# A change to a kernel

A Trainium2 kernel in raw Bass. Each change is traced through the code before it is run; then its result is given, and at the end why.

## The inputs

From the reference program:

~~~python
D_MODEL = 1024
BATCH = 1
SEQ = 512
DEPTH = 2
D_MIX = D_MODEL
SSD_HEADS = 8
SSD_HEAD_DIM = 64
SSD_WIDTH = SSD_HEADS * SSD_HEAD_DIM
SSD_GROUPS = 2
SSD_STATE = 128
SSD_CONV = 4
SSD_CHUNK = 128
SSD_CONV_DIM = SSD_WIDTH + 2 * SSD_GROUPS * SSD_STATE
MLA_HEADS = 4
MLA_Q_LORA = 256
MLA_KV_LORA = 128
MLA_NOPE = 64
MLA_ROPE = 32
MLA_V = 64
MLA_QK = MLA_NOPE + MLA_ROPE
MLA_WIDTH = MLA_HEADS * MLA_V
ROPE_BASE = 10000.0
MOBA_HEADS = 4
MOBA_HEAD_DIM = 64
MOBA_WIDTH = MOBA_HEADS * MOBA_HEAD_DIM
MOBA_BLOCK = 256
MOBA_TOPK = 3
Q_BLOCK = 128
REL_BUCKETS = 32
REL_MAX_DIST = 128
N_EXPERTS = 16
N_EXPERT_GROUPS = 4
EXPERTS_PER_GROUP = N_EXPERTS // N_EXPERT_GROUPS
TOPK_GROUPS = 1
TOPK_EXPERTS = 2
D_EXPERT = 512
EPS = 1e-6
IN_SIZES = (SSD_WIDTH, SSD_CONV_DIM, SSD_HEADS, MLA_Q_LORA, MLA_KV_LORA, MLA_ROPE, MOBA_WIDTH, MOBA_WIDTH, MOBA_WIDTH)
N_IN = sum(IN_SIZES)
kernel_name = "hybrid_ssd_mla_moba_moe_block"
~~~

The reference program's inputs, by name, type and shape:

~~~text
x: float32 [1, 512, 1024]
c: float32 [1, 1024]
ada_w: float32 [2, 1024, 6144]
ada_b: float32 [2, 6144]
norm_mix_g: float32 [2, 1024]
norm_ffn_g: float32 [2, 1024]
w_in: float32 [2, 1024, 2728]
ssd_conv_w: float32 [2, 4, 1024]
ssd_conv_b: float32 [2, 1024]
ssd_dt_bias: float32 [2, 8]
ssd_a_log: float32 [2, 8]
ssd_d: float32 [2, 8]
ssd_norm_g: float32 [2, 512]
mla_q_norm_g: float32 [2, 256]
mla_w_uq: float32 [2, 256, 384]
mla_kv_norm_g: float32 [2, 128]
mla_w_ukv: float32 [2, 128, 512]
mla_q_gain: float32 [2, 96]
mla_k_gain: float32 [2, 96]
mla_out_g: float32 [2, 256]
moba_q_gain: float32 [2, 64]
moba_k_gain: float32 [2, 64]
moba_out_g: float32 [2, 256]
rel_bias: float32 [32, 4]
w_out: float32 [2, 1024, 1024]
router_w: float32 [1024, 16]
router_bias: float32 [16]
moe_w_gate: float32 [2, 16, 1024, 512]
moe_w_up: float32 [2, 16, 1024, 512]
moe_w_down: float32 [2, 16, 512, 1024]
~~~

## The kernel

This version passes the check below. Parts that the changes do not touch are left out, as marked.

~~~python
from contextlib import ExitStack
import numpy as np
import concourse.bass as bass
from concourse import mybir
F32 = mybir.dt.float32
F32R = mybir.dt.float32r
I32 = mybir.dt.int32
ACT = mybir.ActivationFunctionType
ALU = mybir.AluOpType
AX = mybir.AxisListType
P = 128
S, D, DEPTH = 512, 1024, 2
T = S // P
# ... lines 14 to 20 left out
NT = 24
# ... lines 22 to 75 left out
        self.eng, self.sem, self.n = eng, sem, 0
# ... lines 77 to 80 left out
def trunk(nc, A, out, cpack, bucket_oh, relv, hf_rows, y_rows, mod_rows):
    ctx = ExitStack()
    address = {}
    def sb(name, shape, dt=F32):
        address[name] = -(-nc.sbuf_base // 32) * 32
        return ctx.enter_context(nc.sbuf_tensor(name, shape, dt))
    sems = []
    def sem(name):
        sems.append(ctx.enter_context(nc.semaphore(name)))
        return sems[-1]
# ... lines 91 to 104 left out
    pos_i = sb("pos_i", [P, 2, T], I32)
# ... lines 106 to 170 left out
    chosen = view(0, 2 * T, D)
# ... lines 172 to 189 left out
    IN_ORDER = (3, 1, 2, 0, 4, 5)
    yL = view(6816, KD, S, of=work_r)
    out_hi = [biasm_r[:, :, :].rearrange("p a b -> p (a b)")] + [view(n, 2048, of=work_r) for n in (17600, 12288, 14336)]
    def hi_chunk(j, k):
        _, a0, _, buf = next(h for h in hi_parts if h[0] == j and h[1] <= k < h[2])
# ... lines 195 to 261 left out
    zero_wr = sem("further_rows_zeroed")
# ... lines 263 to 299 left out
    bm_cp = sem("b_rows_and_cb_copied")
    xde_dn = sem("xdt_done")
    seg_dn = sem("decay_difference_done")
    seg_ex = sem("decay_exponential_done")
    m_dn = sem("ssd_scores_done")
    yd_ps = sem("y_diag_in_psum")
    yo_ps = sem("y_off_in_psum")
    yo_used = sem("y_off_scaled")
    st_ps = sem("state_in_psum")
    h_dn = sem("state_updated")
    xd_dn = sem("skip_product_done")
    y_dn = sem("ssd_chunk_done")
    ysq = sem("ssd_squares_summed")
    xrs = sem("x_rstd_done")
    crs = sem("latent_rstd_done")
    yrs = sem("mixer_rstd_done")
    hss = sem("head_squares_summed")
    hrs = sem("head_rstd_done")
    qkv_ps = sem("mla_qkv_in_psum")
    qkv_ev = sem("mla_qkv_copied")
    kr_dn = sem("rope_done")
    stg = sem("head_staged")
    qk_ps = sem("qk_transposed")
    q_sb = sem("q_columns_out")
    k_sb = sem("k_columns_out")
    s_ps = sem("scores_in_psum")
    s_sb = sem("scores_biased_and_max")
    p_dn = sem("probs_done")
    pt_ps = sem("probs_transposed")
    pt_ev = sem("probs_columns_out")
    pv_ps = sem("pv_in_psum")
    o_dn = sem("head_output_done")
    yss = sem("mixer_squares_summed")
    yn = sem("mixer_normed")
    yn_ssd = sem("ssd_and_moba_normed")
    yc_ps = sem("mixer_transposed")
    yc_hi = sem("mixer_columns_high_out")
    yc_ev = sem("mixer_columns_out")
    out_w_hi = sem("w_out_high_done")
    out_w_lo = sem("w_out_low_done")
    hf_wr = sem("ffn_rows_stored")
    rt_ps = sem("router_in_psum")
    rt_ex = sem("router_exp_done")
    rt_rows = sem("router_rows_in_psum")
    both_dn = sem("choice_done")
    cmp_dn = sem("comparisons_done")
    rk_ps = sem("ranks_in_psum")
    pos_dn = sem("positions_done")
    sel_dn = sem("slot_selectors_done")
    tab_ps = sem("slot_table_in_psum")
    tab_sb = sem("slot_table_out")
    gat = [sem(f"tokens_gathered{n}") for n in range(2)]
    xt_ps = sem("expert_tokens_transposed")
    xt_ev = sem("expert_tokens_columns_out")
    xl_dn = sem("expert_tokens_low_done")
    w_hi = sem("weights_high_done")
    w_lo = sem("weights_low_done")
    d_hi = sem("down_weights_high_done")
    d_lo = sem("down_weights_low_done")
    hl_lo = sem("hidden_columns_low_done")
    gu_ps = sem("gate_up_in_psum")
    sil = sem("gate_silu_done")
    hid_dn = sem("hidden_done")
    ht_ps = sem("hidden_transposed")
    ht_ev = sem("hidden_columns_out")
    y_ps = sem("expert_out_in_psum")
    y_ev = sem("expert_out_scaled")
    yw = [sem(f"expert_out_stored{n}") for n in range(2)]
    turn = sem("further_tile_turn")
    ov_w = sem("further_weights_loaded")
    ov_g = sem("further_tokens_gathered")
    ov_xp = sem("further_tokens_transposed")
    ov_xe = sem("further_tokens_out")
    ov_gu = sem("further_gate_up_in_psum")
    ov_si = sem("further_silu_done")
    ov_hd = sem("further_hidden_done")
    ov_hp = sem("further_hidden_transposed")
    ov_he = sem("further_hidden_out")
    ov_yp = sem("further_out_in_psum")
    ov_ye = sem("further_out_scaled")
# ... lines 380 to 390 stand in the diff
        src = A["ada_w"][0:1, :, 512 * b:512 * b + 512].rearrange("l (k p) n -> p (l k) n", p=P)
        sp.dma_start(start_bufs[b].rearrange("p (k n) -> p k n", k=KD), src).then_inc(first_ada_ld[b], 16)
    def load_first_in(sp, layer):
        b, w = IN_ORDER[0], min(512, NIN - 512 * IN_ORDER[0])
        src = A["w_in"][bass.ds(layer, 1), :, 512 * b:512 * b + w].rearrange("l (k p) n -> p (l k) n", p=P)
        sp.dma_start(slots[1][:, 0:KD * w].rearrange("p (k n) -> p k n", k=KD), src
                     ).then_inc(next_in0, 16)
    def load_mix_gain(sp, layer):
        sp.dma_start(gain[:], A["norm_mix_g"][bass.ds(layer, 1)].broadcast_to([P, D])).then_inc(next_g, 16)
    first_raw, first_lo = slots[1], slots_r[1]
    first_hi = view(8192, 4096, of=work_r)
    def first_in_hi(a):
        a.wait_ge(next_in0, 16)
        for half in range(2):
            cols = slice(2048 * half, 2048 * half + 2048)
            a.activation(first_hi[:, cols], first_raw[:, cols], ACT.Copy).then_inc(in_w_hi, 1)
    def first_in_lo(v, half, highs):
        cols = slice(2048 * half, 2048 * half + 2048)
        v.wait_ge(in_w_hi, highs + half + 1)
        v.tensor_tensor(first_lo[:, cols], first_raw[:, cols], first_hi[:, cols].bitcast(F32), ALU.subtract
                        ).then_inc(in_w_lo, 1)
    def mix_gain(v):
        v.wait_ge(next_g, 16)
        v.scalar_tensor_tensor(mod[:, D:2 * D], mod[:, D:2 * D], 1.0, gain[:], ALU.add, ALU.mult)
    start_acc = [view(16384 + 512 * j, 512) for j in range(2)]
    one_hot = work[0:33, 12288:12932]
    bias_rows = view(13312, MH, 640)
    with nc.Block() as block:
        @block.sync
        def _(sp):
            sp.dma_start(cst[:], cpack).then_inc(par, 16)
            sp.dma_start(one_hot, bucket_oh).then_inc(slot_ld[2], 16)
            sp.dma_start(prow[0:KD, :], A["c"].rearrange("a (k p) -> (a k) p", p=P)).then_inc(modb_ld, 16)
            first_ada(sp, 0)
            first_ada(sp, 1)
            sp.dma_start(sml[0:32, 0:4], A["rel_bias"]).then_inc(gain_ld, 16)
            sp.dma_start(mod[:, 0:2 * D], A["ada_b"][0:1, 0:2 * D].broadcast_to([P, 2 * D])).then_inc(next_b, 16)
            first_ada(sp, 2)
            first_ada(sp, 3)
            load_mix_gain(sp, 0)
            load_first_in(sp, 0)
            sp.dma_start(x[:], A["x"].rearrange("a (t p) d -> p (a t) d", p=P)).then_inc(slot_ld[0], 16)
            sp.dma_start(rw[:], A["router_w"].rearrange("(p k) e -> p k e", p=P)).then_inc(slot_ld[0], 16)
            sp.dma_start(rbias[:], A["router_bias"].rearrange("(a e) -> a e", a=1).broadcast_to([P, NE])
                         ).then_inc(slot_ld[0], 16)
            sp.wait_ge(ach, 6)
            sp.dma_start(relv, bias_rows).then_inc(slot_ld[1], 16)
            sp.wait_ge(slot_ld[1], 16)
            sp.wait_ge(slot_ld[0], 48)
        @block.tensor
        def _(pe):
            def first_ada_block(b, bank):
                pe.wait_ge(first_ada_ld[b], 16)
                w = start_bufs[b].rearrange("p (k n) -> p k n", k=KD)
                for k in range(KD):
                    mm = pe.matmul(ps[bank][:, :], csil[:, k:k + 1].to_broadcast([P, P]), w[:, k, :],
                                   start=k == 0, stop=k == KD - 1)
                mm.then_inc(ada_ps, 1)
            def first_ada_total(j, bank):
                pe.wait_ge(ada_sm, KD * (j + 1))
                pe.matmul(ps[bank][:, :], ones, start_acc[j], start=True, stop=True).then_inc(ada_ps, 1)
            pe.wait_ge(par, 16)
            pe.wait_ge(modb_ld, 16)
            pe.transpose(ps[5][:, 0:KD], prow[0:KD, :], cst[0:KD, C_ID:C_ID + KD]).then_inc(acc_ps, 1)
            pe.wait_ge(ach, 1)
            first_ada_block(0, 6)
            pe.wait_ge(gain_ld, 16)
            pe.wait_ge(vch, 1)
            for h in range(MH):
                w = sml[0:33, h:h + 1].to_broadcast([33, P])
                pe.matmul(ps[h][:, :], w, one_hot[:, 0:512], start=True, stop=True)
                pe.matmul(ps[4][:, P * h:P * h + P], w, one_hot[:, 512:640], start=True, stop=True).then_inc(acc_ps, 1)
            first_ada_total(0, 7)
            first_ada_block(2, 5)
            pe.wait_ge(ach, 3)
            first_ada_total(1, 0)
        @block.vector
        def _(v):
            def first_ada_sum(j, b):
                acc, w = start_acc[j], start_bufs[b].rearrange("p (k n) -> p k n", k=KD)
                v.wait_ge(first_ada_ld[b], 16)
                for k in range(KD):
                    if k:
                        v.wait_ge(ada_sm, KD * j + k)
                        ins = v.scalar_tensor_tensor(acc, w[:, k, :], csil[:, k:k + 1], acc, ALU.mult, ALU.add)
                    else:
                        ins = v.tensor_scalar(acc, w[:, 0, :], csil[:, 0:1], None, ALU.mult)
                    ins.then_inc(ada_sm, 1)
            def first_ada_out(n, b, bank):
                v.wait_ge(ada_ps, n + 1)
                m_ = mod[:, 512 * b:512 * b + 512]
                v.tensor_tensor(m_, ps[bank][:, :], m_, ALU.add).then_inc(g_used, 1)
            v.wait_ge(slot_ld[2], 16)
            v.wait_ge(gain_ld, 16)
            v.tensor_copy(sml[32:33, 0:4], work[32:33, 12928:12932]).then_inc(vch, 1)
            v.wait_ge(par, 16)
            v.tensor_copy(ident16, ident)
            v.tensor_copy(negt16, negt)
            v.wait_ge(ach, 1)
            first_ada_sum(0, 1)
            v.wait_ge(next_b, 16)
            first_ada_out(0, 0, 6)
            first_ada_out(1, 1, 7)
            first_ada_sum(1, 3)
            first_ada_out(2, 2, 5)
            first_ada_out(3, 3, 0)
            v.wait_ge(g_used, 4)
            mix_gain(v)
            first_in_lo(v, 0, 0)
            first_in_lo(v, 1, 0)
        @block.scalar
        def _(a):
            a.wait_ge(acc_ps, 1)
            a.activation(csil[:], ps[5][:, 0:KD], ACT.Silu).then_inc(ach, 1)
            for h in range(MH):
                a.wait_ge(acc_ps, h + 2)
                a.activation(bias_rows[:, h, 0:512], ps[h][:, :], ACT.Copy).then_inc(ach, 1)
            a.activation(bias_rows[:, :, 512:640], ps[4][:, :].rearrange("p (h n) -> p h n", h=MH), ACT.Copy
                         ).then_inc(ach, 1)
            first_in_hi(a)
    nc.all_engine_barrier(sems_to_clear=all_sems)
# ... lines 512 to 570 left out
    with nc.Fori(0, DEPTH) as L:
        def at_layer(ap, names="a n"):
            return ap[bass.ds(L, 1)]
        with nc.Block() as block:
            def load_in(engine, i):
                b, w = IN_ORDER[i], in_width[IN_ORDER[i]]
                src = A["w_in"][bass.ds(L, 1), :, 512 * b:512 * b + w].rearrange("l (k p) n -> p (l k) n", p=P)
                engine.dma_start(slots[RING["in", b]][:, 0:KD * w].rearrange("p (k n) -> p k n", k=KD), src
                                 ).then_inc(slot_ld[RING["in", b]], 16)
            @block.sync
            def _(sp):
                def load_out(b):
                    sp.wait_ge(*read_by_pe("in", IN_ORDER[4 + b]))
                    src = A["w_out"][bass.ds(L, 1), :, 512 * b:512 * b + 512].rearrange("l (k p) n -> p (l k) n", p=P)
                    sp.dma_start(slots[RING["out", b]].rearrange("p (k n) -> p k n", k=KD), src
                                 ).then_inc(slot_ld[RING["out", b]], 16)
                def load_mla():
                    slot, loaded = slots[RING["mla", 0]], slot_ld[RING["mla", 0]]
                    src = A["mla_w_uq"][bass.ds(L, 1)].rearrange("l (k p) n -> p (l k) n", p=P)
                    sp.dma_start(slot[:, 0:768].rearrange("p (k n) -> p k n", k=2), src).then_inc(loaded, 16)
                    src = A["mla_w_ukv"][bass.ds(L, 1)].rearrange("l p n -> p (l n)")
                    sp.dma_start(slot[:, 768:1280], src).then_inc(loaded, 16)
                def load_ada(m, half):
                    layer, b = ada_block(m, L)
                    buf, loaded, _ = ada_piece(m, half)
                    src = A["ada_w"][bass.ds(layer, 1), 512 * half:512 * half + 512, 512 * b:512 * b + 512]
                    sp.dma_start(buf.rearrange("p (k n) -> p k n", k=4), src.rearrange("l (k p) n -> p (l k) n", p=P)
                                 ).then_inc(loaded, 16)
                def load_ada_bias(j, loaded):
                    layer, b = ada_block(4 * j, L)
                    src = A["ada_b"][bass.ds(layer, 1), 512 * b:512 * b + 2048].rearrange("l (r n) -> (l r) n", r=4)
                    sp.dma_start(ada_rows(j)[0:P:32, :], src).then_inc(loaded, 16)
                def load_bias(n):
                    src = bass.AP(tensor=relv.tensor, offset=relv.offset + 640 * 2 * n + P - 1,
# ... lines 605 to 607 left out
                rows = [(A["ssd_conv_w"][bass.ds(L, 1)].rearrange("l k (f p) -> (l k f) p", p=P), 0, 32, P),
                        (A["ssd_conv_b"][bass.ds(L, 1)].rearrange("l (f p) -> (l f) p", p=P), 32, 8, P),
                        (A["mla_q_norm_g"][bass.ds(L, 1)].rearrange("l (f p) -> (l f) p", p=P), 40, 2, P),
                        (A["mla_kv_norm_g"][bass.ds(L, 1)].rearrange("l (f p) -> (l f) p", p=P), 42, 1, P),
                        (A["ssd_norm_g"][bass.ds(L, 1)].rearrange("l (f p) -> (l f) p", p=P), 43, 4, P),
                        (A["mla_out_g"][bass.ds(L, 1)].rearrange("l (f p) -> (l f) p", p=P), 47, 2, P),
                        (A["moba_out_g"][bass.ds(L, 1)].rearrange("l (f p) -> (l f) p", p=P), 49, 2, P),
                        (A["mla_q_gain"][bass.ds(L, 1)], 51, 1, DQ), (A["mla_k_gain"][bass.ds(L, 1)], 52, 1, DQ),
                        (A["moba_q_gain"][bass.ds(L, 1)], 53, 1, HP), (A["moba_k_gain"][bass.ds(L, 1)], 54, 1, HP)]
                for src, r0, nr, w in rows:
                    sp.dma_start(prow[r0:r0 + nr, 0:w], src).then_inc(par, 16)
                for n, name in enumerate(("ssd_dt_bias", "ssd_a_log", "ssd_d")):
                    sp.dma_start(hpar[:, n, :], A[name][bass.ds(L, 1)].broadcast_to([P, NH])).then_inc(par, 16)
# ... lines 621 to 655 left out
                sp.dma_start(mod[:, 2 * D:4 * D], mod_rows[bass.ds(L, 1), 2 * D:4 * D].broadcast_to([P, 2 * D])
                             ).then_inc(modb_ld, 16)
                sp.wait_ge(pv_ps, 8 * T)
                sp.dma_start(mod[:, 4 * D:], mod_rows[bass.ds(L, 1), 4 * D:].broadcast_to([P, 2 * D])).then_inc(modb_ld, 16)
# ... lines 660 to 662 left out
                def load_expert(n, j, number):
                    w, k = ((w_gate, KD), (w_up, KD), (w_down, 4))[j]
                    sp.dma_start(slots[n].rearrange("p (k n) -> p k n", k=k),
                                 w[bass.ds(L * NE + number, 1)].rearrange("o p k n -> p (o k) n")
# ... lines 667 to 670 left out
                sp.dma_start(gain[:], A["norm_ffn_g"][bass.ds(L, 1)].broadcast_to([P, D])).then_inc(gain_ld, 16)
# ... lines 672 to 698 left out
                load_first_in(sp, (L + 1) % DEPTH)
                sp.dma_start(mod[:, 0:2 * D], mod_rows[bass.ds(L + 1, 1), 0:2 * D].broadcast_to([P, 2 * D])
                             ).then_inc(next_b, 16)
                sp.wait_ge(y_ps, 2 * (NTL - 1))
                load_mix_gain(sp, (L + 1) % DEPTH)
                sp.wait_ge(next_b, 16)
                nov = sp.value_load(ctl[0:1, 0:1], min_val=0, max_val=NOV)
                with sp.If(nov > 1):
                    with sp.Fori(0, NOV - 1) as i:
                        with sp.If(nov > i + 1):
                            sp.wait_ge(turn, i + 1)
                            eid = sp.value_load(ctl[0:1, bass.ds(i + 2, 1)], min_val=0, max_val=NE - 1)
                            for j, (w, k) in enumerate(((w_gate, KD), (w_up, KD), (w_down, 4))):
                                sp.dma_start(FURTHER[j].rearrange("p (k n) -> p k n", k=k),
                                             w[bass.ds(L * NE + eid, 1)].rearrange("o p k n -> p (o k) n")
                                             ).then_inc(ov_w, 16)
            @block.tensor
            def _(pe):
# ... lines 717 to 752 left out
                def keep_warm(count):
                    for _ in range(count):
# ... lines 755 to 758 left out
                for i, b in enumerate(IN_ORDER):
                    wd = in_width[b]
                    w_parts = [in_part(b, half) for half in range(2)]
                    for t in range(T):
# ... lines 763 to 766 left out
                        for k in range(KD):
# ... lines 768 to 771 left out
                            _, lo, hi = (ap.rearrange("p (k n) -> p k n", k=4)[:, k % 4, :] for ap in w_parts[k // 4])
# ... lines 773 to 1019 left out
                def out_products(b, t, ks, opens=False, closes=False):
                    n = group_no[("out", b, t)]
                    for k in ks:
                        if t == 0 and k % 4 in (0, 2):
                            pe.wait_ge(out_w_lo, 2 * b + k // 4 + 1)
                        _, lo, hi = (ap.rearrange("p (k n) -> p k n", k=4)[:, k % 4, :] for ap in out_part(b, k // 4))
# ... lines 1026 to 1084 left out
                def gate_up(e, odd, first=False):
                    pe.wait_ge(xl_dn, 2 * e + 2)
                    if not first:
# ... lines 1088 to 1102 left out
                def down(e, odd, first=False):
# ... lines 1104 to 1106 left out
                    if not first:
# ... lines 1108 to 1126 left out
                gate_up(0, 0, first=True)
                turn_x(1, 1)
                turn_h(0)
                for e in range(1, NTL):
# ... lines 1131 to 1133 left out
                    down(e - 1, (e - 1) % 2, first=e == 1)
# ... lines 1135 to 1141 left out
                with pe.If(nov > 1):
                    pe.wait_ge(y_ev, 2 * NTL)
                    with pe.Fori(0, NOV - 1) as i:
                        with pe.If(nov > i + 1):
# ... lines 1146 to 1178 left out
            @block.scalar
            def _(a):
# ... lines 1181 to 1187 left out
                def in_weights_hi(i):
                    if i:
                        a.wait_ge(*in_loaded(IN_ORDER[i]))
                    for half in range(2):
                        raw, _, hi = in_part(IN_ORDER[i], half)
# ... lines 1193 to 1328 left out
                def out_weights_hi(b, half):
                    if half == 0:
                        a.wait_ge(*out_loaded(b))
                    raw, _, hi = out_part(b, half)
# ... lines 1333 to 1410 left out
                def weights_hi(e, odd, parts, first=False):
                    for m in parts:
                        j, k0, k1, buf = hi_parts[m]
                        if m % 2 == 0:
                            a.wait_ge(*expert_loaded(e, odd, j))
                            if not first:
# ... lines 1417 to 1419 left out
                for t in range(T):
# ... lines 1421 to 1423 left out
                    if t == T - 2:
                        weights_hi(0, 0, (0,), first=True)
# ... lines 1426 to 1431 left out
                weights_hi(0, 0, (1, 2, 3), first=True)
# ... lines 1433 to 1437 left out
                def silu(e, first=False):
                    a.wait_ge(gu_ps, 2 * e + 1)
                    if not first:
# ... lines 1441 to 1455 left out
                def expert_turn(e, odd, first=False):
                    silu(e, first)
# ... lines 1458 to 1463 left out
                for e in range(NTL - 1):
                    expert_turn(e, e % 2, first=e == 0)
# ... lines 1466 to 1472 left out
                with a.If(nov > 1):
                    with a.Fori(0, NOV - 1) as i:
                        with a.If(nov > i + 1):
# ... lines 1476 to 1483 left out
            @block.vector
            def _(v):
# ... lines 1486 to 1541 left out
                def mixer_rows(combine):
                    g_ = mod[:, D:2 * D]
                    def chosen_added(t, j):
                        if combine:
                            if j == 0:
                                v.wait_ge(cg[t], 32)
                            else:
                                v.wait_ge(vch, step.n)
                            ins = v.scalar_tensor_tensor(x[:, t, :], chosen[:, 2 * t + j, :], w12[:, j, t:t + 1],
# ... lines 1551 to 1600 left out
                with v.If(L > 0):
                    mixer_rows(True)
                vch1 = step.n
                with v.If(L < 1):
# ... lines 1605 to 1947 left out
                v.tensor_copy(pos_i[:].rearrange("p a t -> p (a t)"), pf).then_inc(pos_dn, 1)
# ... lines 1949 to 1968 left out
                def hidden(e, first=False):
                    v.wait_ge(sil, e + 1)
                    v.wait_ge(gu_ps, 2 * e + 2)
                    if not first:
                        v.wait_ge(ht_ps, e)
                    v.tensor_tensor(hid, ps[1][:, :], sg, ALU.mult).then_inc(hid_dn, 1)
                def y_out(e, odd, first=False, halves=(0, 1)):
                    if not first:
# ... lines 1977 to 1980 left out
                                        gf[:, 512 * b:512 * b + 512], ALU.mult).then_inc(y_ev, 1)
                def x_low(e):
                    for j in range(2):
                        v.wait_ge(xt_ev, 2 * e + (1 + j))
                        v.tensor_tensor(xeL[:, 4 * j:4 * j + 4, :], ps[2 + j][:, :].rearrange("p (k n) -> p k n", k=4),
                                        xeT_r[:, 4 * j:4 * j + 4, :].bitcast(F32),
                                        ALU.subtract).then_inc(xl_dn, 1)
                def expert_turn(e, odd, first=False):
                    weights_lo(e + 1, 1 - odd, (0, 1))
                    hidden(e, first)
                    x_low(e + 1)
                    weights_lo(e + 1, 1 - odd, (2, 3))
                def hidden_low(e):
                    v.wait_ge(ht_ev, e + 1)
                    v.tensor_tensor(hT_lo, ps[4][:, :].rearrange("p (k n) -> p k n", k=4), hT_r.bitcast(F32),
                                    ALU.subtract).then_inc(hl_lo, 1)
                def down_lo(e, odd, parts=(0, 1, 2)):
                    for m in parts:
                        k0, k1, buf = down_high(e)[m]
                        v.wait_ge(d_hi, 3 * e + (m + 1))
                        cols = slice(1024 * k0, 1024 * k1)
                        v.tensor_tensor(slots_r[3 * odd + 2][:, cols], slots[3 * odd + 2][:, cols], buf.bitcast(F32),
                                        ALU.subtract).then_inc(d_lo, 1)
                weights_lo(0, 0, (1,))
                x_low(0)
                weights_lo(0, 0, (2, 3))
                for e in range(NTL - 1):
                    expert_turn(e, e % 2, first=e == 0)
                    if e:
                        y_out(e - 1, (e - 1) % 2, first=e <= 2)
                    hidden_low(e)
                    down_lo(e, e % 2)
                v.wait_ge(pos_dn, 2)
                nov = v.value_load(ctl[0:1, 0:1], min_val=0, max_val=NOV)
                def slot_tokens(n):
                    v.tensor_tensor(over_hot, bc(cst[:, C_IOTA:C_IOTA + P].unsqueeze(1), T, P),
                                    bc(over_tok[:, n, :].unsqueeze(2), T, P), ALU.is_equal)
                def add_by_token(n, b, t):
                    x_ = x[:, t, 512 * b:512 * b + 512]
                    return v.scalar_tensor_tensor(x_, ps[2 * t + b][:, :], over_w[:, t, n:n + 1], x_, ALU.mult, ALU.add)
                hidden(NTL - 1)
                v.wait_ge(hid_dn, NTL)
                slot_tokens(0)
                down_lo(NTL - 1, (NTL - 1) % 2, (0, 1))
                y_out(NTL - 2, (NTL - 2) % 2)
                down_lo(NTL - 1, (NTL - 1) % 2, (2,))
                hidden_low(NTL - 1)
                e = NTL - 1
                first_in_lo(v, 0, 2 * (len(IN_ORDER) - 1))
                y_out(e, e % 2, halves=(0,))
                first_in_lo(v, 1, 2 * (len(IN_ORDER) - 1))
                y_out(e, e % 2, halves=(1,))
                v.wait_ge(next_b, 16)
                mix_gain(v)
                with v.If(nov > 1):
                    for n in range(1, NOV):
                        with v.If(nov > n):
                            for b in range(2):
                                for t in range(T):
                                    v.wait_ge(cb_ps, 2 * T * (n - 1) + T * b + t + 1)
                                    ins = add_by_token(n - 1, b, t)
                            ins.then_inc(ov_x, 1)
                            v.wait_ge(ov_si, n)
                            v.tensor_tensor(hid, ps[1][:, :], sg, ALU.mult).then_inc(ov_hd, 1)
                            v.wait_ge(ov_hd, n)
                            slot_tokens(n)
                            v.wait_ge(ov_x, n)
                            v.tensor_copy(over_w[:, :, 0:1], over_w[:, :, n:n + 1])
                            v.wait_ge(ov_yp, n)
                            v.tensor_tensor(ysb[:, 0, 0:512], ps[6][:, :], gf[:, 0:512], ALU.mult)
                            v.tensor_tensor(ysb[:, 0, 512:1024], ps[7][:, :], gf[:, 512:1024], ALU.mult).then_inc(ov_ye, 1)
                            v.wait_ge(cb_ps, 2 * T * (n + 1))
                for b in range(2):
                    for t in range(T):
                        v.wait_ge(cb_ps, T * b + t + 1)
                        add_by_token(0, b, t)
            @block.gpsimd
            def _(g):
                step = Counted(g, gch)
                def rstd(dst, src, width, done):
# ... lines 2061 to 2072 stand in the diff
                step(g.memset(zeros, 0.0))
                y3_ = y_rows.rearrange("(p n) d -> p n d", n=NT)[:, NE:NT, :]
                g.dma_start(y3_.rearrange("p n (b m) -> p (n b) m", b=2),
                            zeros.unsqueeze(1).to_broadcast([P, 2 * (NT - NE), 512])).then_inc(zero_wr, 16)
                def store_ada_rows(j):
                    layer, b = (L, 4 + 4 * j) if j < 2 else (L + 1, 0)
                    g.wait_ge(ada_row, 4 * (j + 1))
                    dst = mod_rows[bass.ds(layer, 1), 512 * b:512 * b + 2048].rearrange("l (r n) -> (l r) n", r=4)
                    g.dma_start(dst, ada_rows(j)[0:P:32, :]).then_inc(row_st[j], 16)
                store_ada_rows(0)
                g.wait_ge(c_ss, 2 * T)
                rstd(rs_c[:, 0:4], ss_c[:, 0:4], 256, crs)
                rstd(rs_c[:, 4:8], ss_c[:, 4:8], 128, crs)
                g.wait_ge(hss, 1)
                rstd(rs_h[:, 32:64], ss_h[:, 32:64], HP, hrs)
                def skip(c):
                    g.wait_ge(xs_cp, c + 1)
                    if c > 0:
                        g.wait_ge(y_dn, c)
                    else:
                        g.wait_ge(h_ps, 2 * T)
                        g.wait_ge(par, 14 * 16)
                    g.tensor_tensor(xd.rearrange("p (h n) -> p h n", h=NH), xs[:, c % 2, :].rearrange("p (h n) -> p h n", h=NH),
                                    hpar[:, 2, :].unsqueeze(2).to_broadcast([P, NH, HP]), ALU.mult).then_inc(xd_dn, 1)
                kr = proj[:, :, KR0:KR0 + DR]
                def times_rstd(dst, src, rstd_, n):
                    return g.tensor_tensor(dst, src, rstd_.to_broadcast([P, T, n]), ALU.mult)
                def stage(h):
                    if h in (2, 3, 6, 7):
                        g.wait_ge(qk_ps, 2 * h - 2)
                    q3, k3 = staged(h)
                    hd = HEADS[h]
                    hh = hd % MH
                    c0 = 0 if hd < MH else 32
                    rq = rs_h[:, c0:c0 + 16].rearrange("p (t h) -> p t h", t=T)[:, :, hh:hh + 1]
                    rk_ = rs_h[:, c0 + 16:c0 + 32].rearrange("p (t h) -> p t h", t=T)[:, :, hh:hh + 1]
                    if hd < MH:
                        if hd == 0:
                            g.wait_ge(hrs, 2)
                        step(times_rstd(q3, qrow[:, :, DQ * hh:DQ * hh + DQ], rq, DQ))
                        step(times_rstd(k3[:, :, 0:DN], kv[:, :, 128 * hh:128 * hh + DN], rk_, DN))
                        times_rstd(k3[:, :, DN:DQ], kr, rk_, DR).then_inc(stg, 1)
                    else:
                        step(times_rstd(q3[:, :, 0:HP], proj[:, :, MQ0 + HP * hh:MQ0 + HP * hh + HP], rq, HP))
                        times_rstd(k3[:, :, 0:HP], proj[:, :, MK0 + HP * hh:MK0 + HP * hh + HP], rk_, HP).then_inc(stg, 1)
                    g.wait_ge(stg, h + 1)
                def y_norm(c, gr):
                    y_ = proj[:, c, 256 * gr:256 * gr + 256]
                    g.tensor_scalar(y_, y_, rs_y[:, 2 * c + gr:2 * c + gr + 1], None, ALU.mult).then_inc(yn_ssd, 1)
                    g.wait_ge(yn_ssd, 2 * c + gr + 1)
                cos = cst[:, C_COS:C_COS + 64].rearrange("p (t n) -> p t n", t=T)
                sin = cst[:, C_SIN:C_SIN + 64].rearrange("p (t n) -> p t n", t=T)
                def rope(h):
                    src = qrow[:, :, DQ * h + DN:DQ * h + DQ] if h < MH else proj[:, :, KR0:KR0 + DR]
                    x1, x2 = src[:, :, 0:16], src[:, :, 16:32]
                    ta, tb, tc, td = (rtmp[:, k, 64 * h:64 * h + 64].rearrange("p (t n) -> p t n", t=T) for k in range(4))
                    g.tensor_tensor(ta, x1, cos, ALU.mult).then_inc(gch, 1)
                    g.tensor_tensor(tb, x2, sin, ALU.mult).then_inc(gch, 1)
                    g.tensor_tensor(tc, x1, sin, ALU.mult).then_inc(gch, 1)
                    g.tensor_tensor(td, x2, cos, ALU.mult).then_inc(gch, 1)
                    step.n += 4
                    g.wait_ge(gch, step.n)
                    step(g.tensor_tensor(x1, ta, tb, ALU.subtract))
                    ins = g.tensor_tensor(x2, tc, td, ALU.add)
                    if h < MH:
                        step(ins)
                    else:
                        ins.then_inc(kr_dn, 1)
                g.wait_ge(hrs, 1)
                g.wait_ge(*ada_added(NEARLY - 2, 1))
                stage(0)
                store_ada_rows(1)
                skip(0)
                stage(1)
                g.wait_ge(qkv_ev, 2 * T)
                rope(0)
                rope(1)
                skip(1)
                rope(2)
                rope(3)
                rope(4)
                stage(2)
                skip(2)
                g.wait_ge(hss, 2)
                rstd(rs_h[:, 0:32], ss_h[:, 0:32], DQ, hrs)
                stage(3)
                skip(3)
                stage(4)
                g.wait_ge(y_dn, T)
                stage(5)
                g.wait_ge(ysq, 8)
                rstd(rs_y[:, 0:8], ss_y[:, 0:8], 256, yrs)
                g.wait_ge(yrs, 1)
                for n in range(4):
                    y_norm(n // 2, n % 2)
                stage(6)
                for n in range(4, 8):
                    y_norm(n // 2, n % 2)
                stage(7)
                g.wait_ge(yss, T)
                rstd(rs_y[:, 12:16], ss_y[:, 12:16], 256, yrs)
                g.wait_ge(yrs, 2)
                for t in range(T):
                    y_ = proj[:, t, MQ0:MQ0 + 256]
                    g.tensor_scalar(y_, y_, rs_y[:, 12 + t:13 + t], None, ALU.mult).then_inc(yn_ssd, 1)
                g.wait_ge(yss, 2 * T)
                rstd(rs_y[:, 8:12], ss_y[:, 8:12], 256, yrs)
                store_ada_rows(2)
                hf = hf_rows.rearrange("(t p) d -> t p d", p=P)
                for t in range(T):
                    g.wait_ge(xss, T + t + 1)
                    rstd(rs_x[:, t:t + 1], ss_x[:, t:t + 1], D, xrs)
                    g.wait_ge(hrow_dn, T + 2 * (t + 1))
                    g.dma_start(hf[t], h_row(T, t)).then_inc(hf_wr, 16)
                g.wait_ge(hf_wr, 16 * T)
                g.wait_ge(tab_sb, 1)
                def gather(dst, col, sem_):
                    g.indirect_dma_start(out=dst, out_offset=None, in_=hf_rows,
                                         in_offset=bass.IndirectOffsetOnAxis(ap=col, axis=0)).then_inc(sem_, 16)
                yv = y_rows.rearrange("(p n) d -> n p d", n=NT)
                for e in range(NE + 4):
                    if e < NTL:
                        if e >= 2:
                            g.wait_ge(xt_ps, 2 * e - 2)
                        if e == NE:
                            g.wait_ge(tab_sb, 2)
                        gather(xg[:, e % 2, :], slot_idx[:, e:e + 1], gat[e % 2])
                    if e >= 4:
                        g.wait_ge(y_ev, 2 * (e - 4) + 2)
                        g.dma_start(yv[e - 4], ysb[:, e % 2, :]).then_inc(yw[e % 2], 16)
                g.wait_ge(pos_dn, 2)
                nov = g.value_load(ctl[0:1, 0:1], min_val=0, max_val=NOV)
                g.wait_ge(row_st[2], 16)
                g.wait_ge(xt_ev, 2 * NTL)
                g.wait_ge(gu_ps, 2 * (NTL - 1))
                with g.If(nov > 1):
                    g.wait_ge(y_ps, 2 * NTL)
                    g.memset(turn_mark[:], 0).then_inc(turn, 1)
                    for i in range(1, NOV):
                        with g.If(nov > i):
                            gather(xg[:, 1, :], slot_idx[:, NE + i:NE + i + 1], ov_g)
                            g.wait_ge(ov_ye, i)
# ... lines 2215 to 2225 stand in the diff
                v.wait_ge(cg[t], 32)
                v.scalar_tensor_tensor(x[:, t, :], chosen[:, 2 * t, :], w12[:, 0, t:t + 1], x[:, t, :], ALU.mult, ALU.add
                                       ).then_inc(vch, 1)
                v.wait_ge(vch, t + 1)
                v.scalar_tensor_tensor(x[:, t, :], chosen[:, 2 * t + 1, :], w12[:, 1, t:t + 1], x[:, t, :],
                                       ALU.mult, ALU.add).then_inc(cdn, 1)
        @block.sync
        def _(sp):
            for t in range(T):
                sp.wait_ge(cdn, t + 1)
                sp.dma_start(out[0, P * t:P * t + P, :], x[:, t, :]).then_inc(par, 16)
            sp.wait_ge(par, 16 * T)
    ctx.close()
_INS = ["x", "c", "ada_w", "ada_b", "norm_mix_g", "norm_ffn_g", "w_in", "ssd_conv_w", "ssd_conv_b", "ssd_dt_bias",
        "ssd_a_log", "ssd_d", "ssd_norm_g", "mla_q_norm_g", "mla_w_uq", "mla_kv_norm_g", "mla_w_ukv", "mla_q_gain",
        "mla_k_gain", "mla_out_g", "moba_q_gain", "moba_k_gain", "moba_out_g", "rel_bias", "w_out", "router_w",
        "router_bias", "moe_w_gate", "moe_w_up", "moe_w_down"]
def kernel(**inputs):
    import concourse.bacc as _bacc
    from concourse.bass_utils import run_bass_kernel_spmd as _run
    nc = _bacc.Bacc("TRN2", target_bir_lowering=False, num_devices=1)
    arrays, aps = {}, {}
    for name in _INS:
        a = np.ascontiguousarray(inputs[name])
        arrays[f"in_{name}"] = a
        aps[name] = nc.dram_tensor(f"in_{name}", a.shape, mybir.dt.from_np(a.dtype), kind="ExternalInput").ap()
    cpack, bucket_oh = shape_constants()
    arrays["shape_constants"], arrays["bucket_one_hot"] = cpack, bucket_oh
    cp = nc.dram_tensor("shape_constants", cpack.shape, F32, kind="ExternalInput").ap()
    bo = nc.dram_tensor("bucket_one_hot", bucket_oh.shape, F32, kind="ExternalInput").ap()
    out = nc.dram_tensor("out", (1, S, D), F32, kind="ExternalOutput").ap()
    relv = nc.dram_tensor("bias_by_distance", (P, MH, 640), F32, kind="Internal").ap()
    hf_rows = nc.dram_tensor("ffn_rows", (S, D), F32, kind="Internal").ap()
    y_rows = nc.dram_tensor("expert_rows", (P * NT, D), F32, kind="Internal").ap()
    mod_rows = nc.dram_tensor("modulation_rows", (DEPTH + 1, 6 * D), F32, kind="Internal").ap()
    trunk(nc, aps, out, cp, bo, relv, hf_rows, y_rows, mod_rows)
    r = _run(nc, [arrays], core_ids=[0])
    return r.results[0]["out"]
~~~

## The check

Each version is built for the chip and then run in the instruction-level simulator with its race detector on. The run must end, and the outputs must be finite and agree with the reference within bounds. A version can fail by a data race, a semaphore race, a deadlock, NaN or inf, wrong values, a read of memory that it has not written, or a refusal by the build. The simulator fills memory that was never written with NaN and refuses most reads of bytes that still belong to an earlier tile.

## Change 1, to the kernel above

~~~diff
--- before.py
+++ after.py
@@ -380,11 +380,10 @@
     ov_x = sem("further_tiles_added")
     cb_ps = sem("over_tile_by_token_in_psum")
     cdn = sem("token_tile_combined")
+    cg = [sem(f"choices_gathered{n}") for n in range(T)]
     first, last = sems[0].num, sems[-1].num
     assert last - first == len(sems) - 1
-    cg = [sem(f"choices_gathered{n}") for n in range(T)]
-    all_sems = range(first, sems[-1].num + 1)
-    assert all_sems[-1] - first == len(sems) - 1
+    all_sems = range(first, last + 1)
     start_bufs = [slots[3], slots[4], actT[:, :, :].rearrange("p a b -> p (a b)"), slots[2]]
     FURTHER = (slots[0], actT[:, :, :].rearrange("p a b -> p (a b)"), slots[2])
     def first_ada(sp, b):
@@ -2061,12 +2060,14 @@
                     step(g.tensor_scalar(dst, src, 1.0 / width, EPS, ALU.mult, ALU.add))
                     g.tensor_tensor(dst, dst, cst[:, C_HALF:C_HALF + 1].to_broadcast(list(dst.shape)), ALU.pow
                                     ).then_inc(done, 1)
-                def gather_chosen():
+                def gather_chosen(t, j):
+                    g.indirect_dma_start(out=chosen[:, 2 * t + j, :], out_offset=None, in_=y_rows,
+                                         in_offset=bass.IndirectOffsetOnAxis(ap=pos_i[:, j, t:t + 1], axis=0)
+                                         ).then_inc(cg[t], 16)
+                with g.If(L > 0):
                     for t in range(T):
                         for j in range(2):
-                            g.indirect_dma_start(out=chosen[:, 2 * t + j, :], out_offset=None, in_=y_rows,
-                                                 in_offset=bass.IndirectOffsetOnAxis(ap=pos_i[:, j, t:t + 1], axis=0)
-                                                 ).then_inc(cg[t], 16)
+                            gather_chosen(t, j)
                 for t in range(T):
                     g.wait_ge(xss, t + 1)
                     rstd(rs_x[:, t:t + 1], ss_x[:, t:t + 1], D, xrs)
@@ -2215,11 +2216,15 @@
                             g.memset(turn_mark[:], 0).then_inc(turn, 1)
                 g.wait_ge(yw[0], 8 * NE)
                 g.wait_ge(yw[1], 8 * NE)
-                g.sem_clear(range(cg[0].num, cg[-1].num + 1))
-                g.dma_reset(range(first, cg[-1].num + 1))
-                gather_chosen()
         nc.all_engine_barrier(sems_to_clear=range(first, last + 1))
     with nc.Block() as block:
+        @block.gpsimd
+        def _(g):
+            for t in range(T):
+                for j in range(2):
+                    g.indirect_dma_start(out=chosen[:, 2 * t + j, :], out_offset=None, in_=y_rows,
+                                         in_offset=bass.IndirectOffsetOnAxis(ap=pos_i[:, j, t:t + 1], axis=0)
+                                         ).then_inc(cg[t], 16)
         @block.vector
         def _(v):
             for t in range(T):
~~~

### Trace

1. Hunks in order.
 - Hunk 1: `cg` (4 semaphores) is created before `first, last` are taken. `last` becomes `cg[-1].num`, and `all_sems` becomes `range(first, last + 1)`.
 - Hunk 2: `gather_chosen` takes `(t, j)` and is called 8 times under `g.If(L > 0)`, at the head of the gpsimd part of the layer. It touches `chosen` (work columns 0 to 8191), `pos_i`, `y_rows` and `cg[t]`.
 - Hunk 3: at the end of the layer, `sem_clear` of `cg`, `dma_reset` and the 8 gathers are removed.
 - Hunk 4: the last block gets a gpsimd part with the same 8 gathers.

2. Semaphore range. Could the contiguity assertion fail now? `sem()` appends to `sems`, so `last` is the last `cg`, and `assert last - first == len(sems) - 1` covers the same set that the old second assertion covered through `all_sems[-1] - first`. The number of semaphores and their creation order are unchanged (`cdn`, then the four of `cg`). The assertion therefore holds if the old one did. The set cleared after the start block is the same as before.

3. Values of `cg` through the loop.
 - After the start block, the barrier sets them to 0.
 - L = 0: `g.If(L > 0)` is false, so there is no increment. On the vector engine `with v.If(L > 0): mixer_rows(True)` is false too, so nothing waits on `cg`. The closing barrier clears 0 to 0.
 - L = 1: gpsimd issues 8 gathers, two per `cg[t]`, each `then_inc(cg[t], 16)`, for a total of 32. The vector engine waits `v.wait_ge(cg[t], 32)` at j = 0. The full sum of both DMAs is awaited, so neither can stand in for the other. The closing barrier, which now includes `cg`, clears 32 to 0.
 - Last block: the counts start at 0, two gathers give 32, and `v.wait_ge(cg[t], 32)` is met. There is no value left over from L = 1 that could let this wait through early, because `range(first, last + 1)` now includes `cg`.

4. Does the barrier's clear of `cg` race with increments in flight? In L = 1 the vector engine passes all four `cg` waits before reaching the barrier, and 32 is everything that is posted. The increments have landed, and their only waiter is past. In L = 0 there are none. In the old order the gathers' counts on `cg` did cross the barrier, which is why `cg` stood outside its range. Now none crosses it, so widening the range fits the move.

5. Removed `g.dma_reset(range(first, cg[-1].num + 1))`. Would DMA semaphores be reused in an illegal state without it? The Trainium skill's DMA page asks that a DMA semaphore be 0 at its first use. The start block uses `par`, `slot_ld`, `next_b` and others as DMA semaphores, and the printed code puts only `nc.all_engine_barrier(sems_to_clear=all_sems)` between that use and the loop's use of `par` and `slot_ld`. The passing kernel reuses DMA semaphores there with that barrier alone. `cg` now goes through the same kind of barrier, so nothing that the removed reset alone supplied is visible.

6. Waits removed with hunk 3: none. `g.wait_ge(yw[0], 8 * NE)` and its twin stay. Stores run for e = 4 to 19, so 8 land on each parity: 8 x 16 = 128 = 8 x 16 for NE = 16. Every expert row is in DRAM before gpsimd enters the barrier, and the gathers come after it, in the next layer or in the last block. The read of `y_rows` follows its writes.

7. `pos_i`. The last printed write is `v.tensor_copy(pos_i...).then_inc(pos_dn, 1)` in the previous layer. The barrier stands between it and the gathers. Previously the order came from `g.wait_ge(pos_dn, 2)`; now both hold. In L = 1 the next write of `pos_i` comes late in the vector program, after the vector engine has waited for every `cg[t]`, so the index reads are complete. Each `ap=pos_i[:, j, t:t + 1]` is the same operand as before.

8. The zero-fill of `y_rows` in L = 1 is the riskiest neighbour. gpsimd issues the gathers and, later on the same queue, `g.dma_start(y3_..., zeros...)`, which writes rows NE to NT - 1 of each partition. Queue order does not order these two DMAs. Can the zero DMA overwrite rows that a gather still reads? Between them stands `for t in range(T): g.wait_ge(xss, t + 1)` with `rstd` on `ss_x`. The squares of tile t need the combined `x[:, t, :]`, which the vector engine makes after `cg[t]` reaches 32. For t = 0 this says gather pair 0 has landed; for t = 3 it says pair 3. All four are needed before the memset and the zero DMA. The line that increments `xss` is left out, but its name and its use require the combined tile, and this chain ordered the old gathers too.

9. Could gpsimd and the vector engine block each other? The gathers are issued before gpsimd's first `xss` wait, and nothing on gpsimd stands before them. So the vector engine's `cg` wait is always met, then `xss` follows. Had the gathers come after the `xss` loop, this would have been a cycle; they do not.

10. `chosen` in work columns 0 to 8191. What else touches those bytes at the head of L = 1? `first_hi` lies at 8192 to 12287, just past the end: 8 x 1024 = 8192. Earlier uses from layer L - 1 are behind the barrier, whereas the old gathers had to share time with `w_hi` and the further tiles through waits on `xt_ev`, `gu_ps` and `y_ps`. Any other writer at the head of L = 1 would have collided with the vector engine's reads of `chosen` in the old code as well, and those reads start only after the gathers land. The left-out writers cannot be listed. The new placement narrows the window on the old side and leaves it unchanged on the new side.

11. Last block. The gathers write `chosen`, and the vector engine reads it after `cg[t] >= 32`. `x` was last updated by `add_by_token(0, b, t)`, before the barrier. `vch` is cleared by the barrier, so `v.wait_ge(vch, t + 1)` counts 1, 2, 3, 4, and `cdn` feeds the stores. Could the zero DMA of L = 1 still be writing? It was issued long before, and no printed line waits on `zero_wr`; its waiter is in left-out code or absent. The gathers now come no earlier than they did, with one more barrier between, so no order is lost.

12. Legality. The gathers are issued from gpsimd, where the Trainium skill's DMA page puts indirect DMA. An indirect DMA inside `g.If` already exists with `gather(xg[:, 1, :], ..., ov_g)`. `L` is used on gpsimd in `store_ada_rows`, and `v.If(L > 0)` shows the form of the condition. The shapes [P, D] with a [P, 1] index are unchanged.

13. Weighing. No certain fault was found. The change gives up overlap and replaces gathers issued before the barrier and awaited after it with gathers wholly inside one phase. The riskiest new access is the L = 1 gather of `y_rows` against the zero DMA, closed by `g.wait_ge(xss, t + 1)` behind `v.wait_ge(cg[t], 32)`. What remains is the unseen `xss` and `zero_wr` code and the reset behaviour of the barrier. The forecast is that the version passes, only slower.

Verdict before the run: it passes the check (chance of passing: 92 in 100).

### Result

The version failed with a semaphore race.

~~~text
SemaphoreRace: Pool (I-7437) drains, which waits for semaphore $121 further_rows_zeroed to reach 32, the software DGE's count for the DMAs it queued on it, but the semaphore is at 16 after being decremented or cleared without a dma_reset: on hardware Pool is still waiting (dma_reset the semaphore before clearing it).
~~~

## Trying a fix

Hunk 3 removed `g.dma_reset(...)`, which step 5 judged dispensable. `zero_wr`, semaphore $121 `further_rows_zeroed`, is raised by one gpsimd DMA of 16 per layer. The loop's closing barrier clears the semaphore but not the software DGE's count. Layer 0 brings both to 16; after the clear, layer 1 brings the semaphore to 16 and the count to 32, so Pool's drain I-7437 waits for 32. The start block's printed DMAs all come from `sp`, so its barrier proves nothing here. The repair is to reset every gpsimd DMA semaphore before the loop's closing barrier clears it: `hf_wr`, `row_st`, `gat`, `yw` and, when `nov > 1`, `ov_g` have the same slip, and so has `cg` between layer 1 and the last block. Pool's end of layer, after both `yw` waits, is the old place.

~~~diff
--- before.py
+++ after.py
@@ -2217,4 +2217,5 @@
                 g.wait_ge(yw[0], 8 * NE)
                 g.wait_ge(yw[1], 8 * NE)
+                g.dma_reset(range(first, last + 1))
         nc.all_engine_barrier(sems_to_clear=range(first, last + 1))
     with nc.Block() as block:
~~~

The reset covers the same semaphores as the removed one, since `last` is now the number of `cg[-1]`, and the barrier's clear follows it. Counts and semaphores then both start each layer, and the last block, from zero. By that point `cg` stands at 0 or at a landed 32, ordered through the `xss` waits, so no separate clear is needed. What remains is a second fault in left-out code that touches `chosen` or `y_rows` early in layer 1; that seems unlikely. Chance of passing: 88 in 100.

The patched version passed the check.

The run confirms that resetting on Pool before the barrier's clear removes the fault; the patched version was not run on a chip. It cures the fault: each trip and the last block start with count and semaphore level. The hoisted `cg`, the wider clear and the moved gathers all stay; of the change it takes back only the removal of `dma_reset`. That `xss` orders the landed `cg` rests on left-out lines.

## Why change 1 failed

The rule comes from the message: clearing a semaphore leaves the software DGE's own count of the DMAs queued on it standing, and it asks for a `dma_reset` of the semaphore before the clear. The passing kernel cleared `cg` just before its reset and still passed, with the reset ahead of the next DMAs queued on `cg`. The passing kernel was protected by `g.dma_reset(range(first, cg[-1].num + 1))`, which covered `cg` and every semaphore that the closing barrier clears. By the message, Pool would still be waiting on hardware; no chip run is shown.

The trace in hindsight. Step 5 went wrong: "nothing that the removed reset alone supplied is visible". It asked about DMA semaphores in general, but of those that Pool's DMAs raise it looked only at `cg`, although the removed range began at `first`. Its precedent, "The passing kernel reuses DMA semaphores there with that barrier alone", does not carry over: the start block has no gpsimd part.

Steps 3 and 4 tracked only semaphore values. "There is no value left over" held for the semaphore, but the count on each `cg[t]` would have stayed at 32 and reached 64 in the last block, against a semaphore at 32 (not run). Step 11 had `zero_wr` in hand and looked only for a waiter.

The printed code had the evidence: a reset before a clearing barrier, with only the eight gathers between, inside a loop that queues Pool DMAs on many semaphores besides `cg`. The patched version keeps such a reset.

To carry over. When a change removes a `dma_reset`, list every semaphore in its range that gpsimd DMAs increment, and carry both the semaphore and the software DGE's count through each clear and the next loop trip. A clear that is safe for DMAs issued from sync is no precedent for Pool's.
